# A change to a kernel

A Trainium2 kernel in raw Bass. Each change is traced through the code before it is run; then its result is given, and at the end why.

## The inputs

From the reference program:

~~~python
D_MODEL = 1024
BATCH = 1
SEQ = 256
DEPTH = 1
GRID_W = 64
CTX_LEN = 256
EPS = 1e-6
GLA_HEADS = 4
GLA_DK = 64
GLA_DV = 128
GLA_QK = GLA_HEADS * GLA_DK
GLA_V = GLA_HEADS * GLA_DV
GLA_RANK = 16
GLA_GATE_NORM = 16.0
GLA_CHUNK = 16
SSD_HEADDIM = 64
SSD_INNER = 512
SSD_HEADS = SSD_INNER // SSD_HEADDIM
SSD_GROUPS = 2
SSD_HEADS_PER_GROUP = SSD_HEADS // SSD_GROUPS
SSD_STATE = 128
SSD_CHUNK = 128
SSD_CONV_DIM = SSD_INNER + 2 * SSD_GROUPS * SSD_STATE
SSD_CONV_K = 3
MIX_WIDTH = GLA_V + SSD_INNER
IN_SPLITS = (GLA_QK, GLA_QK, GLA_V, GLA_V, GLA_RANK, SSD_INNER, SSD_CONV_DIM, SSD_HEADS)
IN_DIM = sum(IN_SPLITS)
IN_OFFSETS = tuple(int(o) for o in np.cumsum(IN_SPLITS)[:-1])
N_EXPERTS = 32
TOP_K = 4
D_FF = 1024
SWIGLU_LIMIT = 7.0
SWIGLU_ALPHA = 1.702
MOE_BLOCK = 256
kernel_name = "hybrid_gla_ssd_moe_prefix_dit"
~~~

The reference program's inputs, by name, type and shape:

~~~text
x: float32 [1, 256, 1024]
c: float32 [1, 1024]
ctx: float32 [1, 256, 1024]
c_ctx: float32 [1024]
w_mod: float32 [1, 1024, 6144]
b_mod: float32 [1, 6144]
norm1: float32 [1, 1024]
w_in: float32 [1, 1024, 3096]
gla_w_gk_up: float32 [1, 2, 16, 256]
gla_b_gk: float32 [1, 2, 256]
gla_norm: float32 [1, 128]
ssd_conv_w: float32 [1, 3, 3, 1024]
ssd_conv_b: float32 [1, 1024]
ssd_dt_bias: float32 [1, 2, 8]
ssd_A_log: float32 [1, 2, 8]
ssd_D: float32 [1, 8]
ssd_norm: float32 [1, 512]
w_out: float32 [1, 1024, 1024]
norm2: float32 [1, 1024]
w_router: float32 [1, 1024, 32]
b_router: float32 [1, 32]
w_gate_up: float32 [1, 32, 1024, 2048]
b_gate_up: float32 [1, 32, 2048]
w_down: float32 [1, 32, 1024, 1024]
b_down: float32 [1, 32, 1024]
final_norm: float32 [1024]
~~~

## The kernel

This version passes the check below. Parts that the changes do not touch are left out, as marked.

~~~python
from contextlib import ExitStack
import concourse.bass as bass
from concourse import mybir
F32 = mybir.dt.float32
I32 = mybir.dt.int32
ALU = mybir.AluOpType
ACT = mybir.ActivationFunctionType
AX = mybir.AxisListType
P = 128
D = 1024
KC = D // P
T = 256
TX = 256
NT = T // P
EPS = 1e-6
GH, DK, DV = 4, 64, 128
RANK = 16
GATE_NORM = 16.0
BLK = 64
NB = T // BLK
NPT = P // BLK
KNEAR, KV = NPT * P, NPT * (P + T)
CLAMP = 40.0
SH, HP, SG, NS = 8, 64, 2, 128
HPG = SH // SG
SI = SH * HP
GRID = 64
ROWS = T // GRID
NE = 32
FF = 1024
SLOTS = 64
NJ = NE + 15
FEW = 4
LIMIT, ALPHA = 7.0, 1.702
UNIT = 2048
N_SMALL = 11
NSLOT = 12
FSLOT = 10
N_MOD1, N_IN, N_MOD2, N_OUT = 8, 12, 16, 4
N_FRONT = N_MOD1 + N_IN + N_MOD2 + N_OUT
SPAN = 384
def bc(ap, shape):
    return ap.to_broadcast(shape)
def job_tables(nc, v, S, step, total, nblk, incl, job_no, w, JE, JQ, ints, ones):
    V = nc.vector
    TT, TS, STT = V.tensor_tensor, V.tensor_scalar, V.scalar_tensor_tensor
    n = NJ + 1
    step(TS(nblk, total, SLOTS + 0.5, 1.0, ALU.is_gt, ALU.add))
    for b in range(2, T // SLOTS):
        step.settle()
        step(STT(out=nblk, in0=total, scalar=b * SLOTS + 0.5, in1=nblk, op0=ALU.is_gt, op1=ALU.add))
    step.settle()
    step(V.tensor_tensor_scan(incl, bc(ones[:, 0:1], [P, NE]), nblk, 0.0, ALU.mult, ALU.add))
    step.settle()
    step(TS(ints[:, 2 * n:2 * n + NE], incl, -1.0, None, ALU.add))
    row = lambda ap: bc(ap.rearrange("p (a e) -> p a e", a=1), [P, n, NE])
    step(TT(w, row(incl), bc(job_no[:, 0:n].rearrange("p (i a) -> p i a", a=1), [P, n, NE]), ALU.is_le))
    step.settle()
    step(V.tensor_reduce(JE, w, AX.X, ALU.add))
    step.settle()
    step(TT(w, w, row(nblk), ALU.mult))
    step.settle()
    step(V.tensor_reduce(JQ, w, AX.X, ALU.add))
    step.settle()
    step(TT(JQ, job_no[:, 0:n], JQ, ALU.subtract))
    step.settle()
    step(TS(JQ, JQ, float(T // SLOTS - 1), None, ALU.min))
    step.settle()
    step(V.tensor_copy(ints[:, 0:n], JE))
    step.settle()
    V.tensor_copy(ints[:, n:2 * n], JQ).then_inc(S["job_tables"], 1)
def layer_kernel(nc, A, out):
    with ExitStack() as ctx:
        def sb(name, cols, parts=P, dt=F32):
            return ctx.enter_context(nc.sbuf_tensor(name, [parts, cols], dt))[:]
        def sem(name):
            return ctx.enter_context(nc.semaphore(name))
        ring = sb("ring", NSLOT * UNIT)
        bank = [ctx.enter_context(nc.psum_tensor(f"bank{i}", [P, 512], F32))[:] for i in range(8)]
        def slot(i):
            return ring[:, i * UNIT:(i + 1) * UNIT]
# ... lines 82 to 88 left out
        brows = hA[0:NE, 0:3072]
# ... lines 90 to 95 left out
        h2 = cB[:, 2048:4096].rearrange("p (t c) -> p t c", t=NT)
# ... lines 97 to 103 left out
        fB = sb("fB", 4096)
# ... lines 105 to 114 left out
        g1b, sh2b, w2b, g2b = (gB[:, 1024 * i:1024 * (i + 1)] for i in range(4))
# ... lines 116 to 119 left out
        x_tm = pB[:, 0:2048].rearrange("p (t c) -> p t c", t=2)
# ... lines 121 to 131 left out
        part_no = sb("part_no", SLOTS)
# ... lines 133 to 153 left out
        stat = sb("stat", 32)
# ... lines 155 to 159 left out
        RT, GT = (qv[1][:, i * 2 * (NE + 1):(i + 1) * 2 * (NE + 1)].rearrange("p (t j) -> p t j", t=2) for i in range(2))
        JE, JQ = kx[0][:, 0:NJ + 1], kx[0][:, P:P + NJ + 1]
# ... lines 162 to 165 left out
        cnt = fB[:, 3856:3952].rearrange("p (i e) -> p i e", i=3)
        S_j = fB[:, 2048:2176].rearrange("p (t s) -> p t s", t=2)
        SG_j = fB[:, 2176:2432].rearrange("p (t s) -> p t s", t=2)
        SGT = fB[:, 2432:2688].rearrange("p (t c) -> p t c", t=2)
# ... lines 170 to 175 left out
        job_sel = fB[0:NE, 3712:3776]
# ... lines 177 to 192 left out
        S = {n: sem(n) for n in names}
        class Steps:
            def __init__(self, eng, sm):
                self.eng, self.sm, self.n = eng, sm, 0
            def __call__(self, ins):
                self.n += 1
                ins.then_inc(self.sm, 1)
            def settle(self):
                self.eng.wait_ge(self.sm, self.n)
        MISC = (bank[2], bank[7])
        M_MODT, M_CB, M_B = 0, 1, 3
        M_ACOL = 4
        M_GLA = 5
        M_X = 13
        X_ORDER = (2, 3, 0, 1)
        M_ST = 17
        M_YOFF = 19
        M_ROWS = (23, 24, 25, 26, 29, 30, 31, 32)
        M_MIXT = (27, 28, 33, 34)
        M_H2T = 35
        def in_item_bank(i):
            return bank[3 + i % 2]
        def op_bank(r):
            return bank[(3, 4, 1, 0)[r]]
        def rb_bank(i):
            return bank[(3, 4, 1)[i % 3]]
        FM = [("gk", 0, True)] + [("xbc", m, m < 6) for m in range(8)] + [("k", 0, True), ("k", 1, True),
                                                                       ("q", 0, False), ("q", 1, False)]
        TM = [("dt", 0, 0), ("v", 0, 0), ("v", 0, 1), ("v", 1, 0), ("v", 1, 1),
              ("g", 0, 0), ("g", 1, 0), ("z", 0, 0), ("z", 1, 0)]
        U_IN = N_MOD1
        U_MOD2 = U_IN + N_IN
        U_OUT = U_MOD2 + N_MOD2
        def consumed(u):
            if u < U_IN:
                return S["mod1_used"], u + 1
            if u < U_IN + 6:
                return S["fm_done"], 2 * (u - U_IN) + 3
            if u < U_MOD2:
                return S["tm_done"], (3, 5, 6, 7, 8, 9)[u - U_IN - 6]
            if u < U_OUT:
                return S["mod2_used"], u - U_MOD2 + 1
            return S["op_done"], 4 if u < U_OUT + 2 else 8
        def front_slot(u):
            return slot(u % FSLOT)
        def await_unit(eng, u):
            eng.wait_ge(loaded[u % FSLOT], 16 * (u // FSLOT + 1))
        GU = A["w_gate_up"].rearrange("e (k p) f -> e k p f", p=P)
        DN = A["w_down"].rearrange("e (i k p) f -> e i p k f", p=P, k=2)
        block = ctx.enter_context(nc.Block())
        @block.sync
        def _(sp):
# ... lines 245 to 265 left out
            def expert_unit(i, gate_up, down):
                dst = slot(i)
                if i < KC:
                    sp.dma_start(dst, gate_up[i]).then_inc(loaded[i], 16)
                else:
                    sp.dma_start(dst.rearrange("p (k n) -> p k n", k=2), down[i - KC]).then_inc(loaded[i], 16)
# ... lines 272 to 277 left out
            def dyn(e):
                return (GU[bass.ds(e, 1)].rearrange("e k p f -> (e k) p f"),
                        DN[bass.ds(e, 1)].rearrange("e i p k f -> (e i) p k f"))
# ... lines 281 to 287 left out
            for t in range(NT):
                sp.wait_ge(S["out_ready"], t + 1)
                sp.dma_start(out[0, t * P:(t + 1) * P, :], x_tm[:, t, :]).then_inc(S["stored"], 16)
            sp.wait_ge(S["stored"], 16 * NT)
        @block.gpsimd
        def _(pool):
# ... lines 294 to 327 left out
            step.settle()
            nc.gpsimd.memset(stat, 0.0).then_inc(S["consts"], 1)
            for dst, src in small:
                pool.dma_start(dst, src).then_inc(S["small_in"], 16)
# ... lines 332 to 337 left out
            pool.wait_ge(S["o_done"], 2)
            pool.dma_start(wr, A["w_router"].rearrange("(k p) e -> p k e", p=P)).then_inc(S["late_in"], 16)
            pool.dma_start(n2row, A["norm2"].partition_broadcast(P)).then_inc(S["late_in"], 16)
            pool.dma_start(fnrow, A["final_norm"].partition_broadcast(P)).then_inc(S["late_in"], 16)
            pool.wait_ge(S["ydiag_done"], SH)
            pool.wait_ge(S["segm_ready"], 2 * SH)
            pool.dma_start(x_tm, A["x"].rearrange("(t p) c -> p t c", p=P)).then_inc(S["late_in"], 16)
            pool.dma_start(brows, A["b_moe"]).then_inc(S["late_in"], 16)
            pool.wait_ge(S["op_done"], 8)
            nc.gpsimd.iota(job_no, [[1, NJ + 1]], base=0, channel_multiplier=0,
                           allow_small_or_imprecise_dtypes=True).then_inc(S["slots_ready"], 1)
            nc.gpsimd.iota(slot_q.rearrange("p (q a s) -> p q a s", a=2, s=SLOTS), [[SLOTS, T // SLOTS], [0, 2], [1, SLOTS]],
                           base=0, channel_multiplier=0, allow_small_or_imprecise_dtypes=True).then_inc(S["slots_ready"], 1)
        @block.scalar
        def _(sc):
            step = Steps(sc, S["act"])
            A_ = nc.scalar.activation
# ... lines 355 to 358 left out
            for k in range(KC):
                A_(sq[k], hT[:, k, :], ACT.Square).then_inc(S["sq_ready"], 1)
            sc.wait_ge(S["rinv_ready"], 1)
            A_(rstd1, rstd1, ACT.Sqrt).then_inc(S["rstd_ready"], 1)
# ... lines 363 to 380 left out
            def conv_silu(m):
                n = T + TX if m < 6 else T
                sc.wait_ge(S["conv_ready"], m + 1)
                A_(conv[:, m, 0:n], conv[:, m, 0:n], ACT.Silu).then_inc(S["conv_act"], 1)
# ... lines 385 to 394 left out
            def tm_evac(i):
                kind, half, c = TM[i]
                b = in_item_bank(len(FM) + i)
                sc.wait_ge(S["tm_done"], i + 1)
                if kind == "dt":
                    A_(dtr, b[:, 0:4 * SH].rearrange("p (t h) -> p t h", t=4), ACT.Copy).then_inc(S["tm_evac"], 1)
                    return
                col = {"v": 0, "g": 512, "z": 1024}[kind] + 256 * half
                dst = (vx if c else vgz)[:, :, col:col + 256]
                A_(dst, b.rearrange("p (t c) -> p t c", t=2), ACT.Copy).then_inc(S["tm_evac"], 1)
# ... lines 405 to 411 left out
            def decay_exps(n):
# ... lines 413 to 419 left out
                if d == 0:
                    A_(qd[n], pre[:, n, 0, 1:T + 1], ACT.Exp, scale=up).then_inc(S["exp_ready"], 1)
                    A_(kx[b], pre[:, n, 1, 1:TX + 1], ACT.Exp, scale=-up,
                       bias=stat[:, 16 + n:17 + n]).then_inc(S["exp_ready"], 1)
                else:
                    A_(qd[n], pre[:, n, 0, 0:T], ACT.Exp, scale=-up,
                       bias=stat[:, 16 + n:17 + n]).then_inc(S["exp_ready"], 1)
                    A_(kx[b], pre[:, n, 1, 0:TX], ACT.Exp, scale=up).then_inc(S["exp_ready"], 1)
            def o_copy(c):
                sc.wait_ge(S["o_done"], c + 1)
                ov_ = o_sb.rearrange("p (t h v) -> p t h v", t=2, h=GH)
                for e in range(2):
                    src = bank[5 + e].rearrange("p (t c v) -> p t c v", t=2, c=2)[:, :, c, :]
                    A_(ov_[:, :, 2 * c + e, :], src, ACT.Copy).then_inc(S["o_copied"], 1)
# ... lines 434 to 454 left out
            for a in range(8):
                last = A_(sqout[:, a * DV:(a + 1) * DV], o_sb[:, a * DV:(a + 1) * DV], ACT.Square,
                          accum_out=stat[:, a:a + 1])
            last.then_inc(S["gla_sq"], 1)
            sc.wait_ge(S["gst"], 1)
            A_(stat[:, 0:8], stat[:, 0:8], ACT.Sqrt).then_inc(S["gsq"], 1)
            def mod_row(i):
                sc.wait_ge(S["misc_filled"], M_ROWS[i] + 1)
                sc.wait_ge(S["misc_read"], M_ROWS[i])
                A_(gB[:, 512 * i:512 * (i + 1)], MISC[M_ROWS[i] % 2], ACT.Identity,
                   bias=1.0 if i in (4, 5) else 0.0).then_inc(S["misc_read"], 1)
            def mix_t(half, t):
                m = M_MIXT[2 * half + t]
                sc.wait_ge(S["misc_filled"], m + 1)
                sc.wait_ge(S["misc_read"], m)
                A_(mixT[:, 4 * half:4 * half + 4, t * P:(t + 1) * P],
                   MISC[m % 2].rearrange("p (q c) -> p q c", q=4), ACT.Copy).then_inc(S["misc_read"], 1)
# ... lines 472 to 485 left out
            sc.wait_ge(S["sst"], 1)
            A_(stat[:, 8:12], stat[:, 8:12], ACT.Sqrt).then_inc(S["ssq"], 1)
            for i in range(4, 8):
                mod_row(i)
            mix_t(1, 0)
            mix_t(1, 1)
            def h2_t(t):
                for half in range(2):
                    m = M_H2T + 2 * t + half
                    sc.wait_ge(S["misc_filled"], m + 1)
                    sc.wait_ge(S["misc_read"], m)
                    A_(h2T[:, 4 * half:4 * half + 4, t * P:(t + 1) * P],
                       MISC[m % 2].rearrange("p (q c) -> p q c", q=4), ACT.Copy).then_inc(S["misc_read"], 1)
            for t in range(NT):
                sc.wait_ge(S["xnew_ready"], 2 * (t + 1))
                A_(fB[:, 2048:3072], x_tm[:, t, :], ACT.Square,
                   accum_out=stat[:, 20 + t:21 + t]).then_inc(S["nsq"], 1)
                sc.wait_ge(S["nst"], t + 1)
                A_(stat[:, 22 + t:23 + t], stat[:, 22 + t:23 + t], ACT.Sqrt).then_inc(S["nsq"], 1)
                if t == 0:
                    h2_t(0)
            h2_t(1)
            sc.wait_ge(S["ex_ready"], 1)
            A_(rt[3], rt[3], ACT.Exp).then_inc(S["ex_done"], 1)
            def job(j):
                sc.wait_ge(S["gm_ready"], j + 1)
                A_(sig, gm, ACT.Sigmoid, scale=ALPHA).then_inc(S["sig_ready"], 1)
# ... lines 513 to 524 left out
            for t in range(NT):
                sc.wait_ge(S["fsq"], t + 1)
                A_(h2[:, t, :], x_tm[:, t, :], ACT.Square, accum_out=stat[:, 24 + t:25 + t]).then_inc(S["fst"], 1)
            for t in range(NT):
                sc.wait_ge(S["fsq"], NT + t + 1)
                A_(stat[:, 26 + t:27 + t], stat[:, 26 + t:27 + t], ACT.Sqrt).then_inc(S["fst"], 1)
        @block.tensor
        def _(pe):
            mm = nc.tensor.matmul
            def misc_begin(i):
                if i >= 2:
                    pe.wait_ge(S["misc_read"], i - 1)
                return MISC[i % 2]
            def mod_unit(u, dst, k, used):
                await_unit(pe, u)
                w = front_slot(u)
                for g in range(4):
                    last = mm(dst[32 * g:32 * g + 32, :], cs[:, k, :], w[:, 512 * g:512 * (g + 1)],
                              start=(k == 0), stop=(k == KC - 1))
                last.then_inc(used, 1)
# ... lines 545 to 578 left out
            def fm_unit(a):
                fm_chunk(a)
                fm_chunk(a + 1)
# ... lines 582 to 651 left out
            def gla_scores(n):
# ... lines 653 to 655 left out
                for e in range(2):
                    rows = slice(64 * e, 64 * e + 64)
                    b = bank[e]
                    if n >= 1:
                        pe.wait_ge(S["pt_ready"], 2 * (n - 1) + e + 1)
                    elif e == 0:
                        pe.wait_ge(S["row1_ready"], 1)
# ... lines 663 to 691 left out
            def gla_out(c):
                pe.wait_ge(S["pt_ready"], 4 * (c + 1))
                pe.wait_ge(S["misc_read"], M_GLA + 4 * (c + 1))
                if c == 0:
# ... lines 696 to 708 left out
            def x_t(i):
                b = misc_begin(M_X + i)
                t = X_ORDER[i]
                for m in range(4):
                    last = nc.tensor.transpose(b[:, m * P:(m + 1) * P], conv[:, m, t * P:(t + 1) * P], ident)
                last.then_inc(S["misc_filled"], 1)
# ... lines 715 to 733 left out
                pe.wait_ge(S["xw_ready"], d + 1)
                for g in range(SG):
                    for t in range(2):
                        last = mm(b[:, 256 * g:256 * (g + 1)], b_tm[:, t, g, :], xw[:, t, d, 256 * g:256 * (g + 1)],
                                  start=(t == 0), stop=(t == 1))
                last.then_inc(S["misc_filled"], 1)
            for t in range(2):
                for d in range(2):
                    b = misc_begin(M_YOFF + 2 * t + d)
                    pe.wait_ge(S["misc_read"], M_ST + d + 1)
                    for g in range(SG):
                        last = mm(b[:, 256 * g:256 * (g + 1)], conv[:, 6 + g, t * P:(t + 1) * P],
                                  sS[:, d, 256 * g:256 * (g + 1)], start=True, stop=True)
                    last.then_inc(S["misc_filled"], 1)
            def row_sums(i):
                h, d = divmod(i, 2)
                b = rb_bank(i)
                if i >= 3:
                    pe.wait_ge(S["arg_ready"], i - 2)
                elif i == 0:
                    pe.wait_ge(S["tm_evac"], len(TM))
                tri = (upper, lower)[d]
                a = [bc(a_tm[:, t, d, h:h + 1], [P, P]) for t in range(2)]
                for t in range(2):
                    dst = b[:, t * P:(t + 1) * P]
                    both = t == 1 - d
                    last = mm(dst, a[t], tri, start=True, stop=not both)
                    if both:
                        last = mm(dst, a[1 - t], ones, start=False, stop=True)
                last.then_inc(S["rb_done"], 1)
            def ssd_out(h):
                pe.wait_ge(S["segm_ready"], 2 * h + 2)
                if h == 0:
                    pe.wait_ge(S["o_copied"], 4)
                for t in range(2):
                    dst = bank[5 + t][:, h * HP:(h + 1) * HP]
                    terms = [(0, 0, 0), (1, 0, 0), (1, 1, 1)] if t == 0 else [(0, 0, 1), (0, 1, 2), (1, 1, 2)]
                    for x, (d, jt, s) in enumerate(terms):
                        last = mm(dst, seg[(2 * h + d) % 4][:, s * P:(s + 1) * P], xdt[:, jt, d, h * HP:(h + 1) * HP],
                                  start=(x == 0), stop=(x == 2))
                last.then_inc(S["ydiag_done"], 1)
            pe.wait_ge(S["pt_ready"], 8)
            for i in range(3):
                row_sums(i)
            def mod_row(i):
                b = misc_begin(M_ROWS[i])
                pe.wait_ge(S["row2_ready"], i // 4 + 1)
                g = 32 * (i % 4)
                mm(b, ones[g:g + 1, :], modrow[g:g + 1, i // 4, :], start=True, stop=True
                   ).then_inc(S["misc_filled"], 1)
            def mix_t(half, t):
                b = misc_begin(M_MIXT[2 * half + t])
                pe.wait_ge(S["mix_ready"], half + 1)
                for q in range(4):
                    col = 512 + (4 * half + q) * P
                    last = nc.tensor.transpose(b[:, q * P:(q + 1) * P], vgz[:, t, col:col + P], ident)
                last.then_inc(S["misc_filled"], 1)
            for h in range(SH):
                for d in range(2):
                    m = 2 * h + d
                    if m == KC:
                        pe.wait_ge(S["row2_ready"], 1)
                    mod_unit(U_MOD2 + m, bank[0], m % KC, S["mod2_used"])
                for i in (2 * h + 3, 2 * h + 4):
                    if i < 2 * SH:
                        row_sums(i)
# ... lines 800 to 806 left out
            def out_proj(r, half):
                t, c = divmod(r, 2)
                for k in range(4 * half, 4 * half + 4):
                    await_unit(pe, U_OUT + k // 2)
                    w = front_slot(U_OUT + k // 2)[:, (k % 2) * 1024 + c * 512:(k % 2) * 1024 + c * 512 + 512]
                    last = mm(op_bank(r), mixT[:, k, t * P:(t + 1) * P], w, start=(k == 0), stop=(k == KC - 1),
                              skip_group_check=True)
                last.then_inc(S["op_done"], 1)
# ... lines 815 to 821 left out
                mod_row(i)
            mix_t(1, 0)
            mix_t(1, 1)
            pe.wait_ge(S["misc_read"], M_MIXT[3] + 1)
            for r in range(4):
                out_proj(r, 1)
            for t in range(2):
                for half in range(2):
                    b = misc_begin(M_H2T + 2 * t + half)
                    pe.wait_ge(S["h2_ready"], t + 1)
                    for q in range(4):
                        k = 4 * half + q
                        last = nc.tensor.transpose(b[:, q * P:(q + 1) * P], h2[:, t, k * P:(k + 1) * P], ident)
                    last.then_inc(S["misc_filled"], 1)
                pe.wait_ge(S["misc_read"], M_H2T + 2 * t + 2)
                for k in range(KC):
                    last = mm(bank[5][:, t * NE:(t + 1) * NE], h2T[:, k, t * P:(t + 1) * P], wr[:, k, :],
                              start=(k == 0), stop=(k == KC - 1))
                last.then_inc(S["log_done"], 1)
            b = bank[6]
            pe.wait_ge(S["sel_made"], 1)
            sel = rt[0]
            mm(b[:, 0:NE], s_upper, sel[:, 0, :], start=True, stop=True)
            mm(b[:, NE:2 * NE], s_upper, sel[:, 1, :], start=True, stop=False)
            mm(b[:, NE:2 * NE], ones, sel[:, 0, :], start=False, stop=True)
            mm(b[:, 2 * NE:3 * NE], ones, sel[:, 0, :], start=True, stop=False)
            mm(b[:, 2 * NE:3 * NE], ones, sel[:, 1, :], start=False, stop=True).then_inc(S["rank_done"], 1)
            def acc(t, half):
                return bank[4 + 2 * t + half]
            def gather(j):
                pe.wait_ge(S["s_ready"], j + 1)
                for k in range(KC):
                    for t in range(2):
                        last = mm(bank[3][:, k * SLOTS:(k + 1) * SLOTS], h2[:, t, k * P:(k + 1) * P], S_j[:, t, :],
                                  start=(t == 0), stop=(t == 1))
                last.then_inc(S["gather_done"], 1)
            gather(0)
            pe.wait_ge(S["late_in"], 80)
            def scatter(jobs, first=False, final=False):
                pe.wait_ge(S["y_ready"], jobs + 1)
                pe.wait_ge(S["sgt_ready"], jobs + 1)
                for t in range(2):
                    for half in range(2):
                        rows = slice(64 * half, 64 * half + 64)
                        last = mm(acc(t, half), SGT[rows, t, :], ysb[rows, :], start=first, stop=final,
                                  skip_group_check=True)
                return last
            def job(j, first=False):
                pe.wait_ge(S["sel_ready"], j + 1)
                for b, col in ((bank[0], 0), (bank[1], FF)):
                    for half in range(2):
                        mm(b[64 * half:64 * half + 64, :], job_sel, brows[:, col + 512 * half:col + 512 * half + 512],
                           start=True, stop=False)
                pe.wait_ge(S["xg_ready"], j + 1)
                e = 0 if first else pe.value_load(int_e(j), min_val=0, max_val=NE - 1)
                for k in range(KC):
                    pe.wait_ge(loaded[k], 16 * (e + 1 + N_FRONT // FSLOT))
                    w = slot(k)
                    for b, col in ((bank[0], 0), (bank[1], FF)):
                        for half in range(2):
                            last = mm(b[64 * half:64 * half + 64, :], xg[:, k, :],
                                      w[:, col + 512 * half:col + 512 * half + 512], start=False, stop=(k == KC - 1))
                    last.then_inc(S["moe_used"], 1)
                scatter(j, first).then_inc(S["scat_done"], 1)
                pe.wait_ge(S["sg_ready"], j + 1)
                for t in range(2):
                    last = nc.tensor.transpose(bank[2][:, t * P:(t + 1) * P], SG_j[:, t, :], ident)
                last.then_inc(S["sgt_done"], 1)
                pe.wait_ge(S["act_ready"], j + 1)
                for q in range(4):
                    last = nc.tensor.transpose(bank[0][:, q * P:(q + 1) * P], act[:, q * P:(q + 1) * P], ident)
                last.then_inc(S["actT_done"], 1)
                gather(j + 1)
                pe.wait_ge(S["sgt_ready"], j + 2)
                for half in range(2):
                    last = mm(bank[2][64 * half:64 * half + 64, :], job_sel,
                              brows[:, 2 * FF + 512 * half:2 * FF + 512 * half + 512], start=True, stop=False)
                last.then_inc(S["sel_used"], 1)
                pe.wait_ge(S["actT_ready"], j + 1)
                for c in range(KC):
                    s = KC + c // 2
                    if c % 2 == 0:
                        front = N_FRONT // FSLOT if s < FSLOT else 0
                        pe.wait_ge(loaded[s], 16 * (e + 1 + front))
                    hh, q = divmod(c, 4)
                    for half in range(2):
                        last = mm(bank[2][64 * half:64 * half + 64, :], actT[:, q, 64 * hh:64 * hh + 64],
                                  slot(s)[:, (c % 2) * 1024 + 512 * half:(c % 2) * 1024 + 512 * half + 512],
                                  start=False, stop=(c == KC - 1))
                    if c % 2 == 1:
                        last.then_inc(S["moe_used"], 1)
# ... lines 913 to 920 left out
            with pe.If(last > NE + FEW - 1):
                with pe.Fori(NE + FEW, NJ) as j:
                    with pe.If(last > j - 1):
                        job(j)
            scatter(last + 1, final=True).then_inc(S["moe_done"], 1)
        @block.vector
        def _(v):
            V = nc.vector
            step = Steps(v, S["dve"])
            TT, TS, STT = V.tensor_tensor, V.tensor_scalar, V.scalar_tensor_tensor
            def misc_wait(i):
                v.wait_ge(S["misc_filled"], i + 1)
                return MISC[i % 2]
            def misc_read(ins):
                ins.then_inc(S["misc_read"], 1)
            v.wait_ge(S["sq_summed"], KC)
            step(TS(rstd1, bank[1], 1.0 / D, EPS, ALU.mult, ALU.add))
            step.settle()
            V.reciprocal(rstd1, rstd1).then_inc(S["rinv_ready"], 1)
            v.wait_ge(S["rstd_ready"], 1)
            TT(hT, hT, bc(rstd1.rearrange("p (a t) -> p a t", a=1), [P, KC, T + TX]), ALU.mult).then_inc(S["xh_ready"], 1)
# ... lines 942 to 1042 left out
            def mults(n):
                c, d = divmod(n, 2)
                b = n % 2
                v.wait_ge(S["exp_ready"], 4 * (n + 1))
                kn = k_fm[:, c, 0:P] if d == 0 else k_fm[:, c, P:2 * P]
                near = kv[n][:, 0:KNEAR].rearrange("p (b j) -> p b j", b=NPT)
                far = kv[n][:, KNEAR:KV].rearrange("p (b j) -> p b j", b=NPT)
                step(TT(near, near, bc(kn.rearrange("p (a j) -> p a j", a=1), [P, NPT, P]), ALU.mult))
                step(TT(far, far, bc(k_fm[:, c, 0:T].rearrange("p (a j) -> p a j", a=1), [P, NPT, T]), ALU.mult))
                step(TT(qv[b], qv[b], q_fm[:, c, :], ALU.mult))
                step(TT(qd[n], qd[n], q_fm[:, c, :], ALU.mult))
                TT(kx[b], kx[b], k_fm[:, c, T:T + TX], ALU.mult).then_inc(S["kvmul_ready"], 1)
            def scores(n):
                c, d = divmod(n, 2)
                if n == 0:
                    v.wait_ge(S["kvarg_ready"], 1)
                if n >= 2:
                    v.wait_ge(S["o_done"], 1)
                for e in range(2):
                    v.wait_ge(S["score_done"], 2 * n + e + 1)
                    TT(pt[:, d, e, :], bank[e][:, 0:SPAN], mask[d], ALU.mult).then_inc(S["pt_ready"], 1)
                misc_read(V.tensor_copy(kxT, misc_wait(M_GLA + 2 * n)[:, 0:256]))
                misc_read(V.tensor_copy(gS[:, d, :], misc_wait(M_GLA + 2 * n + 1)[:, 0:DV]))
            args(0)
            v.wait_ge(S["negA_ready"], 1)
# ... lines 1068 to 1073 left out
            step.settle()
            TS(a_tm, a_tm, -1.0, None, ALU.mult).then_inc(S["dt_exp"], 1)
            args(1)
            for g in range(SG):
# ... lines 1078 to 1106 left out
                    if t == 0:
                        step(last)
                last.then_inc(S["xw_ready"], 1)
            for i in range(2, 4):
                misc_read(V.tensor_copy(xs_tm[:, X_ORDER[i], :], misc_wait(M_X + i)))
            v.wait_ge(S["misc_read"], M_X + 4)
            v.wait_ge(S["gla_sq"], 1)
            step(TS(stat[:, 0:8], stat[:, 0:8], 1.0 / DV, EPS, ALU.mult, ALU.add))
            step.settle()
            V.reciprocal(stat[:, 0:8], stat[:, 0:8]).then_inc(S["gst"], 1)
            for d in range(2):
                for t in range(2):
                    step(TT(hp(xdt[:, t, d, :]), hp(xs_tm[:, t, :]),
                            bc(dta[:, t, d, :].rearrange("p (h q) -> p h q", q=1), [P, SH, HP]), ALU.mult))
            ya = y_acc.rearrange("p (t c) -> p t c", t=2)
            for t in range(2):
                step(TT(hp(ya[:, t, :]), hp(xs_tm[:, t, :]),
                        bc(d_row.rearrange("p (h q) -> p h q", q=1), [P, SH, HP]), ALU.mult))
            for d in range(2):
                misc_read(V.tensor_copy(sS[:, d, :], misc_wait(M_ST + d)))
            v.wait_ge(S["xw_ready"], 2)
            ytmp = hA[:, 0:512]
            for t in range(2):
                for d in range(2):
                    b = misc_wait(M_YOFF + 2 * t + d)
                    v.wait_ge(S["misc_read"], M_YOFF + 2 * t + d)
                    step.settle()
# ... lines 1134 to 1153 left out
            def seg_mult(i):
                h, d = divmod(i, 2)
                v.wait_ge(S["segexp_ready"], i + 1)
                TT(seg[i % 4], seg[i % 4], cbm[:, d, h // HPG, :], ALU.mult).then_inc(S["segm_ready"], 1)
            v.wait_ge(S["o_done"], 2)
            seg_arg(0)
            for i in range(2 * SH):
# ... lines 1161 to 1163 left out
                if i == 4:
                    v.wait_ge(S["gsq"], 1)
                    v.wait_ge(S["silu_ready"], 1)
                    for a in range(8):
                        o = o_sb[:, a * DV:(a + 1) * DV]
                        step(STT(out=o, in0=o, scalar=stat[:, a:a + 1], in1=gnrow, op0=ALU.mult, op1=ALU.mult))
                if i == 6:
                    step.settle()
                    gv = vgz[:, :, 512:1024]
                    TT(gv, gv, o_sb.rearrange("p (t c) -> p t c", t=2), ALU.mult).then_inc(S["mix_ready"], 1)
                if i == 7:
                    v.wait_ge(S["mr"], 64)
                    v.wait_ge(S["mod2_used"], KC)
                    TT(modrow[:, 0, :], bank[0], modrow[:, 0, :], ALU.add).then_inc(S["row2_ready"], 1)
            v.wait_ge(S["segm_ready"], 2 * SH)
            v.wait_ge(S["mod2_used"], 2 * KC)
            TT(modrow[:, 1, :], bank[0], modrow[:, 1, :], ALU.add).then_inc(S["row2_ready"], 1)
            v.wait_ge(S["ydiag_done"], SH)
# ... lines 1182 to 1188 left out
            step.settle()
            V.reciprocal(stat[:, 8:12], stat[:, 8:12]).then_inc(S["sst"], 1)
            v.wait_ge(S["ssq"], 1)
            v.wait_ge(S["sn_in"], 16)
# ... lines 1193 to 1197 left out
            last.then_inc(S["mix_ready"], 1)
            v.wait_ge(S["late_in"], 80)
            v.wait_ge(S["misc_read"], M_ROWS[5] + 1)
            step(TT(w2b, w2b, n2row, ALU.mult))
            step(V.memset(RT, -1.0))
            step(V.memset(GT, 0.0))
            for t in range(2):
                for half in range(2):
                    r = 2 * t + half
                    v.wait_ge(S["op_done"], 5 + r)
                    cols = slice(512 * half, 512 * half + 512)
                    tm_ = fB[:, 3072 + 512 * half:3584 + 512 * half] if t else fB[:, cols]
                    TT(tm_, op_bank(r), g1b[:, cols], ALU.mult).then_inc(S["op_read"], 1)
                    v.wait_ge(S["op_read"], r + 1)
                    TT(x_tm[:, t, cols], x_tm[:, t, cols], tm_, ALU.add).then_inc(S["xnew_ready"], 1)
                v.wait_ge(S["nsq"], 2 * t + 1)
                st = stat[:, 22 + t:23 + t]
                step(TS(st, stat[:, 20 + t:21 + t], 1.0 / D, EPS, ALU.mult, ALU.add))
                step.settle()
                V.reciprocal(st, st).then_inc(S["nst"], 1)
                v.wait_ge(S["nsq"], 2 * t + 2)
                step(STT(out=h2[:, t, :], in0=x_tm[:, t, :], scalar=st, in1=w2b, op0=ALU.mult, op1=ALU.mult))
                step.settle()
                TT(h2[:, t, :], h2[:, t, :], sh2b, ALU.add).then_inc(S["h2_ready"], 1)
                if t == 0:
                    v.wait_ge(S["misc_read"], M_ROWS[7] + 1)
                    V.memset(ysb, 0.0).then_inc(S["y_ready"], 1)
            v.wait_ge(S["log_done"], 2)
            b = bank[5][:, 0:2 * NE].rearrange("p (t e) -> p t e", t=2)
            step(TT(lg, b, bc(brrow.rearrange("p (a e) -> p a e", a=1), [P, 2, NE]), ALU.add))
            step.settle()
            for t in range(2):
                step(V.max(top8[:, t, :], lg[:, t, :]))
            step.settle()
            sel, eq, ce, ex = rt
            for t in range(2):
                m4 = top8[:, t, 3:4]
                step(TS(sel[:, t, :], lg[:, t, :], m4, None, ALU.is_gt))
                step(TS(eq[:, t, :], lg[:, t, :], m4, None, ALU.is_equal))
            step.settle()
# ... lines 1238 to 1250 left out
            step.settle()
            TT(sel, sel, eq, ALU.add).then_inc(S["sel_made"], 1)
            v.wait_ge(S["sel_made"], 1)
            v.wait_ge(S["ex_done"], 1)
            step(TT(ex, ex, sel, ALU.mult))
            step.settle()
            step(V.tensor_reduce(stat[:, 28:30], ex, AX.X, ALU.add))
            step.settle()
            step(V.reciprocal(stat[:, 28:30], stat[:, 28:30]))
            step.settle()
            for t in range(2):
                step(TS(GT[:, t, 0:NE], ex[:, t, :], stat[:, 28 + t:29 + t], None, ALU.mult))
            v.wait_ge(S["rank_done"], 1)
            b = bank[6][:, 0:3 * NE].rearrange("p (i e) -> p i e", i=3)
            step(V.tensor_copy(cnt, b))
            step.settle()
            step(STT(out=eq, in0=cnt[:, 0:2, :], scalar=1.0, in1=sel, op0=ALU.add, op1=ALU.mult))
            step.settle()
            step(TS(RT[:, :, 0:NE], eq, -1.0, None, ALU.add))
            step.settle()
            def select_tokens(slots, own):
                for t in range(2):
                    last = TS(S_j[:, t, :], slots, own[:, t, :], None, ALU.is_equal)
                last.then_inc(S["s_ready"], 1)
            def select_gates(slots2, own, gate):
                for t in range(2):
                    last = TS(SG_j[:, t, :], slots2, own[:, t, :], gate[:, t, :], ALU.is_equal, ALU.mult)
                last.then_inc(S["sg_ready"], 1)
            def select_expert(j):
                TS(job_sel, part_no[0:NE, :], JE[0:NE, bass.ds(j, 1)], None, ALU.is_equal).then_inc(S["sel_ready"], 1)
            def xg_copy(j):
                v.wait_ge(S["gather_done"], j + 1)
                V.tensor_copy(xg.rearrange("p k s -> p (k s)"), bank[3]).then_inc(S["xg_ready"], 1)
            def job(j):
                v.wait_ge(S["gather_done"], j + 1)
                e = v.value_load(int_e(j + 1), min_val=0, max_val=NE)
                q = v.value_load(int_q(j + 1), min_val=0, max_val=T // SLOTS - 1)
                select_tokens(slot_q[:, bass.ds(q * (2 * SLOTS), SLOTS)], RT[:, :, bass.ds(e, 1)])
                v.wait_ge(S["moe_used"], NSLOT * j + KC)
                TS(gm, bank[0], LIMIT, None, ALU.min).then_inc(S["gm_ready"], 1)
                TS(act, bank[1], LIMIT, -LIMIT, ALU.min, ALU.max).then_inc(S["up_read"], 1)
                v.wait_ge(S["up_read"], 2 * j + 1)
                v.wait_ge(S["gm_ready"], j + 1)
                STT(out=act, in0=act, scalar=1.0, in1=gm, op0=ALU.add, op1=ALU.mult).then_inc(S["up_read"], 1)
                v.wait_ge(S["up_read"], 2 * j + 2)
                v.wait_ge(S["sig_ready"], j + 1)
                TT(act, act, sig, ALU.mult).then_inc(S["act_ready"], 1)
                v.wait_ge(S["sgt_done"], j + 1)
                v.wait_ge(S["scat_done"], j + 1)
                V.tensor_copy(SGT, bank[2][:, 0:256].rearrange("p (t c) -> p t c", t=2)).then_inc(S["sgt_ready"], 1)
                v.wait_ge(S["actT_done"], j + 1)
                V.tensor_copy(actT, bank[0].rearrange("p (q c) -> p q c", q=4)).then_inc(S["actT_ready"], 1)
                xg_copy(j + 1)
                select_gates(slot_q[:, bass.ds(q * (2 * SLOTS), 2 * SLOTS)], RT[:, :, bass.ds(e, 1)], GT[:, :, bass.ds(e, 1)])
                v.wait_ge(S["sel_used"], j + 1)
                select_expert(j + 1)
                v.wait_ge(S["moe_used"], NSLOT * (j + 1))
                V.tensor_copy(ysb, bank[2]).then_inc(S["y_ready"], 1)
            select_tokens(slot_no[:, 0:SLOTS], RT[:, :, 0:1])
            TS(job_sel, part_no[0:NE, :], 0.0, None, ALU.is_equal).then_inc(S["sel_ready"], 1)
            select_gates(slot_no, RT[:, :, 0:1], GT[:, :, 0:1])
            V.memset(SGT, 0.0).then_inc(S["sgt_ready"], 1)
            xg_copy(0)
            v.wait_ge(S["slots_ready"], 2)
            job_tables(nc, v, S, step, cnt[:, 2, :], cnt[:, 0, :], cnt[:, 1, :], job_no, jobs_w, JE, JQ, ints, ones)
            v.wait_ge(S["job_tables"], 1)
            job(0)
            with v.Fori(1, NE) as j:
                job(j)
            last = v.value_load(int_last(NE - 1), min_val=NE - 1, max_val=NJ - 1)
            with v.Fori(NE, NE + FEW) as j:
# ... lines 1322 to 1328 left out
            for t in range(NT):
# ... lines 1330 to 1333 left out
                step.settle()
                TT(x_tm[:, t, :], x_tm[:, t, :], fB[:, 1024 * t:1024 * (t + 1)], ALU.add).then_inc(S["fsq"], 1)
            for t in range(NT):
                v.wait_ge(S["fst"], t + 1)
                st = stat[:, 26 + t:27 + t]
                step(TS(st, stat[:, 24 + t:25 + t], 1.0 / D, EPS, ALU.mult, ALU.add))
                step.settle()
                V.reciprocal(st, st).then_inc(S["fsq"], 1)
            for t in range(NT):
                v.wait_ge(S["fst"], NT + t + 1)
                STT(out=x_tm[:, t, :], in0=x_tm[:, t, :], scalar=stat[:, 26 + t:27 + t], in1=fnrow, op0=ALU.mult,
                    op1=ALU.mult).then_inc(S["out_ready"], 1)
def kernel(**inputs):
# ... lines 1347 to 1386 left out
    for name, a in arr.items():
        a = np.ascontiguousarray(a)
        arrays[f"in_{name}"] = a
        A[name] = nc.dram_tensor(f"in_{name}", a.shape, mybir.dt.from_np(a.dtype), kind="ExternalInput").ap()
    out = nc.dram_tensor("out_0", (1, T, D), F32, kind="ExternalOutput").ap()
# ... lines 1392 to 1394 left out
~~~

## The check

Each version is built for the chip and then run in the instruction-level simulator with its race detector on. The run must end, and the outputs must be finite and agree with the reference within bounds. A version can fail by a data race, a semaphore race, a deadlock, NaN or inf, wrong values, a read of memory that it has not written, or a refusal by the build. The simulator fills memory that was never written with NaN and refuses most reads of bytes that still belong to an earlier tile.

## Change 1, to the kernel above

~~~diff
--- before.py
+++ after.py
@@ -497,9 +497,11 @@
                     A_(h2T[:, 4 * half:4 * half + 4, t * P:(t + 1) * P],
                        MISC[m % 2].rearrange("p (q c) -> p q c", q=4), ACT.Copy).then_inc(S["misc_read"], 1)
             for t in range(NT):
-                sc.wait_ge(S["xnew_ready"], 2 * (t + 1))
-                A_(fB[:, 2048:3072], x_tm[:, t, :], ACT.Square,
-                   accum_out=stat[:, 20 + t:21 + t]).then_inc(S["nsq"], 1)
+                for half in range(2):
+                    sc.wait_ge(S["xnew_ready"], 2 * t + half + 1)
+                    c = slice(512 * half, 512 * half + 512)
+                    A_(fB[:, 2048 + 512 * half:2560 + 512 * half], x_tm[:, t, c], ACT.Square,
+                       accum_out=stat[:, 20 + t + 4 * half:21 + t + 4 * half]).then_inc(S["nsq"], 1)
                 sc.wait_ge(S["nst"], t + 1)
                 A_(stat[:, 22 + t:23 + t], stat[:, 22 + t:23 + t], ACT.Sqrt).then_inc(S["nsq"], 1)
                 if t == 0:
@@ -737,6 +739,9 @@
                         last = mm(b[:, 256 * g:256 * (g + 1)], b_tm[:, t, g, :], xw[:, t, d, 256 * g:256 * (g + 1)],
                                   start=(t == 0), stop=(t == 1))
                 last.then_inc(S["misc_filled"], 1)
+            pe.wait_ge(S["pt_ready"], 8)
+            for m in range(4):
+                mod_unit(U_MOD2 + m, bank[0], m, S["mod2_used"])
             for t in range(2):
                 for d in range(2):
                     b = misc_begin(M_YOFF + 2 * t + d)
@@ -772,7 +777,6 @@
                         last = mm(dst, seg[(2 * h + d) % 4][:, s * P:(s + 1) * P], xdt[:, jt, d, h * HP:(h + 1) * HP],
                                   start=(x == 0), stop=(x == 2))
                 last.then_inc(S["ydiag_done"], 1)
-            pe.wait_ge(S["pt_ready"], 8)
             for i in range(3):
                 row_sums(i)
             def mod_row(i):
@@ -789,8 +793,7 @@
                     last = nc.tensor.transpose(b[:, q * P:(q + 1) * P], vgz[:, t, col:col + P], ident)
                 last.then_inc(S["misc_filled"], 1)
             for h in range(SH):
-                for d in range(2):
-                    m = 2 * h + d
+                for m in range(2 * h + 4, min(2 * h + 6, 2 * KC)):
                     if m == KC:
                         pe.wait_ge(S["row2_ready"], 1)
                     mod_unit(U_MOD2 + m, bank[0], m % KC, S["mod2_used"])
@@ -825,10 +828,16 @@
             pe.wait_ge(S["misc_read"], M_MIXT[3] + 1)
             for r in range(4):
                 out_proj(r, 1)
+            def gate_up_bias(j):
+                pe.wait_ge(S["sel_ready"], j + 1)
+                for b, col in ((bank[0], 0), (bank[1], FF)):
+                    for half in range(2):
+                        mm(b[64 * half:64 * half + 64, :], job_sel, brows[:, col + 512 * half:col + 512 * half + 512],
+                           start=True, stop=False)
             for t in range(2):
                 for half in range(2):
                     b = misc_begin(M_H2T + 2 * t + half)
-                    pe.wait_ge(S["h2_ready"], t + 1)
+                    pe.wait_ge(S["h2_ready"], 2 * t + half + 1)
                     for q in range(4):
                         k = 4 * half + q
                         last = nc.tensor.transpose(b[:, q * P:(q + 1) * P], h2[:, t, k * P:(k + 1) * P], ident)
@@ -838,6 +847,8 @@
                     last = mm(bank[5][:, t * NE:(t + 1) * NE], h2T[:, k, t * P:(t + 1) * P], wr[:, k, :],
                               start=(k == 0), stop=(k == KC - 1))
                 last.then_inc(S["log_done"], 1)
+            pe.wait_ge(S["late_in"], 80)
+            gate_up_bias(0)
             b = bank[6]
             pe.wait_ge(S["sel_made"], 1)
             sel = rt[0]
@@ -856,7 +867,6 @@
                                   start=(t == 0), stop=(t == 1))
                 last.then_inc(S["gather_done"], 1)
             gather(0)
-            pe.wait_ge(S["late_in"], 80)
             def scatter(jobs, first=False, final=False):
                 pe.wait_ge(S["y_ready"], jobs + 1)
                 pe.wait_ge(S["sgt_ready"], jobs + 1)
@@ -867,11 +877,8 @@
                                   skip_group_check=True)
                 return last
             def job(j, first=False):
-                pe.wait_ge(S["sel_ready"], j + 1)
-                for b, col in ((bank[0], 0), (bank[1], FF)):
-                    for half in range(2):
-                        mm(b[64 * half:64 * half + 64, :], job_sel, brows[:, col + 512 * half:col + 512 * half + 512],
-                           start=True, stop=False)
+                if not first:
+                    gate_up_bias(j)
                 pe.wait_ge(S["xg_ready"], j + 1)
                 e = 0 if first else pe.value_load(int_e(j), min_val=0, max_val=NE - 1)
                 for k in range(KC):
@@ -1110,10 +1117,6 @@
             for i in range(2, 4):
                 misc_read(V.tensor_copy(xs_tm[:, X_ORDER[i], :], misc_wait(M_X + i)))
             v.wait_ge(S["misc_read"], M_X + 4)
-            v.wait_ge(S["gla_sq"], 1)
-            step(TS(stat[:, 0:8], stat[:, 0:8], 1.0 / DV, EPS, ALU.mult, ALU.add))
-            step.settle()
-            V.reciprocal(stat[:, 0:8], stat[:, 0:8]).then_inc(S["gst"], 1)
             for d in range(2):
                 for t in range(2):
                     step(TT(hp(xdt[:, t, d, :]), hp(xs_tm[:, t, :]),
@@ -1124,6 +1127,10 @@
                         bc(d_row.rearrange("p (h q) -> p h q", q=1), [P, SH, HP]), ALU.mult))
             for d in range(2):
                 misc_read(V.tensor_copy(sS[:, d, :], misc_wait(M_ST + d)))
+            v.wait_ge(S["gla_sq"], 1)
+            step(TS(stat[:, 0:8], stat[:, 0:8], 1.0 / DV, EPS, ALU.mult, ALU.add))
+            step.settle()
+            V.reciprocal(stat[:, 0:8], stat[:, 0:8]).then_inc(S["gst"], 1)
             v.wait_ge(S["xw_ready"], 2)
             ytmp = hA[:, 0:512]
             for t in range(2):
@@ -1171,7 +1178,7 @@
                     step.settle()
                     gv = vgz[:, :, 512:1024]
                     TT(gv, gv, o_sb.rearrange("p (t c) -> p t c", t=2), ALU.mult).then_inc(S["mix_ready"], 1)
-                if i == 7:
+                if i == 3:
                     v.wait_ge(S["mr"], 64)
                     v.wait_ge(S["mod2_used"], KC)
                     TT(modrow[:, 0, :], bank[0], modrow[:, 0, :], ALU.add).then_inc(S["row2_ready"], 1)
@@ -1210,18 +1217,25 @@
                     TT(tm_, op_bank(r), g1b[:, cols], ALU.mult).then_inc(S["op_read"], 1)
                     v.wait_ge(S["op_read"], r + 1)
                     TT(x_tm[:, t, cols], x_tm[:, t, cols], tm_, ALU.add).then_inc(S["xnew_ready"], 1)
-                v.wait_ge(S["nsq"], 2 * t + 1)
                 st = stat[:, 22 + t:23 + t]
+                v.wait_ge(S["nsq"], 3 * t + 1)
                 step(TS(st, stat[:, 20 + t:21 + t], 1.0 / D, EPS, ALU.mult, ALU.add))
+                v.wait_ge(S["nsq"], 3 * t + 2)
+                step.settle()
+                step(STT(out=st, in0=stat[:, 24 + t:25 + t], scalar=1.0 / D, in1=st, op0=ALU.mult, op1=ALU.add))
                 step.settle()
                 V.reciprocal(st, st).then_inc(S["nst"], 1)
-                v.wait_ge(S["nsq"], 2 * t + 2)
-                step(STT(out=h2[:, t, :], in0=x_tm[:, t, :], scalar=st, in1=w2b, op0=ALU.mult, op1=ALU.mult))
+                v.wait_ge(S["nsq"], 3 * t + 3)
+                halves = [slice(512 * half, 512 * half + 512) for half in range(2)]
+                for c in halves:
+                    step(STT(out=h2[:, t, c], in0=x_tm[:, t, c], scalar=st, in1=w2b[:, c], op0=ALU.mult, op1=ALU.mult))
                 step.settle()
-                TT(h2[:, t, :], h2[:, t, :], sh2b, ALU.add).then_inc(S["h2_ready"], 1)
+                for c in halves:
+                    TT(h2[:, t, c], h2[:, t, c], sh2b[:, c], ALU.add).then_inc(S["h2_ready"], 1)
                 if t == 0:
                     v.wait_ge(S["misc_read"], M_ROWS[7] + 1)
                     V.memset(ysb, 0.0).then_inc(S["y_ready"], 1)
+                    TS(job_sel, part_no[0:NE, :], 0.0, None, ALU.is_equal).then_inc(S["sel_ready"], 1)
             v.wait_ge(S["log_done"], 2)
             b = bank[5][:, 0:2 * NE].rearrange("p (t e) -> p t e", t=2)
             step(TT(lg, b, bc(brrow.rearrange("p (a e) -> p a e", a=1), [P, 2, NE]), ALU.add))
@@ -1262,9 +1276,7 @@
                 step(TS(GT[:, t, 0:NE], ex[:, t, :], stat[:, 28 + t:29 + t], None, ALU.mult))
             v.wait_ge(S["rank_done"], 1)
             b = bank[6][:, 0:3 * NE].rearrange("p (i e) -> p i e", i=3)
-            step(V.tensor_copy(cnt, b))
-            step.settle()
-            step(STT(out=eq, in0=cnt[:, 0:2, :], scalar=1.0, in1=sel, op0=ALU.add, op1=ALU.mult))
+            step(STT(out=eq, in0=b[:, 0:2, :], scalar=1.0, in1=sel, op0=ALU.add, op1=ALU.mult))
             step.settle()
             step(TS(RT[:, :, 0:NE], eq, -1.0, None, ALU.add))
             step.settle()
@@ -1307,7 +1319,7 @@
                 v.wait_ge(S["moe_used"], NSLOT * (j + 1))
                 V.tensor_copy(ysb, bank[2]).then_inc(S["y_ready"], 1)
             select_tokens(slot_no[:, 0:SLOTS], RT[:, :, 0:1])
-            TS(job_sel, part_no[0:NE, :], 0.0, None, ALU.is_equal).then_inc(S["sel_ready"], 1)
+            step(V.tensor_copy(cnt[:, 2, :], b[:, 2, :]))
             select_gates(slot_no, RT[:, :, 0:1], GT[:, :, 0:1])
             V.memset(SGT, 0.0).then_inc(S["sgt_ready"], 1)
             xg_copy(0)
~~~

### Trace

1. Hunks in order.
 - ACT: the norm-2 Square is split into halves. It touches `fB[:, 2048:3072]`, `stat` columns 20, 21, 24, 25, and `nsq` at three increments per t.
 - PE: `pt_ready` 8 and four `mod_unit`s on bank 0 move ahead of the M_YOFF matmuls. The later loop starts at m = 4.
 - PE: `gate_up_bias` is split out. Bias 0 is issued after the logits, `late_in` 80 moves up, and `h2_ready` counts halves.
 - DVE: the `gst` block moves after the sS copies.
 - DVE: `row2_ready` 1 moves from i = 7 to i = 3.
 - DVE: the norm-2 block follows the new counts, and the first `job_sel` write moves into the t == 0 arm.
 - DVE: `cnt` is no longer copied whole. The STT reads bank 6 directly, and `step(V.tensor_copy(cnt[:, 2, :], b[:, 2, :]))` stands where `job_sel` was made.

2. Counts of `nsq`. For t = 0 ACT gives 1 and 2 (squares) and 3 (Sqrt). For t = 1 it gives 4, 5, 6. DVE waits for 3t+1, 3t+2, 3t+3, that is 1, 2, 3 and 4, 5, 6. ACT waits `xnew_ready` 2t+half+1, so 1, 2, 3, 4, and DVE increments it once per (t, half). Half 0 reads x_tm columns 0:512 while DVE writes 512:1024, which is disjoint. The counts agree.

3. Columns 24 and 25: are they still wanted when the final norm writes them? The second-half sums are read by the STT before `nst`. The final Square writes 24+t through `accum_out` only after `fsq`, which DVE raises after the whole expert loop. The passing code gives each accumulator column one use, while 24 and 25 now get two. The printed calls carry no request to add to the old column, and the Trainium skill (ScalarE activation tables) describes the sum as formed along the free dimension in the engine's accumulator. No failure is shown here.

4. The STT into `st`: TS writes st, then `v.wait_ge(S["nsq"], 3 * t + 2)` and `step.settle()` come before the STT reads it, and another settle precedes the reciprocal. The halves of h2 are settled before the adds. `h2_ready` runs 1 to 4, and PE waits 2t+half+1 for columns 512*half onward, which are exactly k = 4*half to 4*half+3. This closes.

5. Early mod units. Bank 0 was last read by the score product, and `pe.wait_ge(S["pt_ready"], 8)` covers all eight. Units 20 to 23 go in slots 0 to 3 after units 10 to 13, whose consumption is earlier PE work. `row_sums` loses its own wait but stays behind the same one in PE order. Trips: h = 0 does m = 4, 5; h = 1 does 6, 7; h = 2 does 8, 9; h = 6 does 14...

   With 2h+4 at h = 5 the range is 14, 15; at h = 6 it is range(16, 16), empty. Total 4 + 12 = 16, as needed.

6. Deadlock at i = 3? DVE waits `mod2_used` 8, reached on PE in h = 1. Before that PE needs `arg_ready` 1 and 2 for `row_sums(3)` and `row_sums(4)`, plus `segm_ready` 2 if `ssd_out(0)` is among left-out lines 800 to 806. Trips up to i = 2 supply those on the printed ordering. `seg_arg` and lines 1161 to 1163 are partly left out. PE's m == 8 then waits `row2_ready` 1, which DVE raises with no later PE work needed. No cycle is visible.

7. The `gst` move. DVE now waits M_ST fills first. PE fills them after `xw_ready`, which DVE raised earlier, and neither fill needs ACT's `gsq`. No cycle in the printed lines.

8. Bias 0 on banks 0 and 1. `op_bank(2)` is bank 1 and `op_bank(3)` is bank 0. Their DVE reads precede x_tm of t = 1, hence `h2_ready` 4, which PE has met. The moved `late_in` 80 guards `brows`. The banks are free.

9. The operand of that bias. `job_sel = fB[0:NE, 3712:3776]` is now written at t == 0. At t = 1, half = 1 the line `tm_ = fB[:, 3072 + 512 * half:3584 + 512 * half]` gives fB 3584:4096, which contains 3712:3776. So `TT(tm_, op_bank(r), g1b[:, cols], ALU.mult)` overwrites the one-hot. PE reads job_sel after `h2_ready` 4, hence after that overwrite. Nothing rewrites job_sel until `select_expert(1)`. The gate/up bias and the down bias of job 0 use finite residual products as selector. It is an ordered access but wrong data: a certain value fault, as far as b_moe is not zero.

10. Is step 9 also a race? job_sel and tm_ are both DVE writes. Between them stands `v.wait_ge(S["op_read"], 3)`, met by a DVE instruction issued after the job_sel write. The Trainium skill states that the VectorE queue is strict FIFO, and the passing code itself relies on the last of two TS carrying the increment. PE's read is ordered by h2_ready. So this one shows as values rather than as a race.

11. `STT(out=eq, in0=b[:, 0:2, :], ..., in1=sel)`: one PSUM input, one SBUF input, fp32, after `rank_done`. Legal for VectorE.

12. `cnt[:, 2, :]`. The writer is now `step(V.tensor_copy(cnt[:, 2, :], b[:, 2, :]))`. The first reader is in `job_tables`: `step(TS(nblk, total, SLOTS + 0.5, 1.0, ALU.is_gt, ALU.add))` with total = `cnt[:, 2, :]`. What waits lie between?
 - `select_gates`: two TS, increment `sg_ready`, no wait.
 - memset SGT: increment, no wait.
 - `xg_copy(0)`: waits `gather_done` 1. PE's `gather(0)` waits `s_ready` 1, raised by `select_tokens`, which is issued before the copy.
 - `v.wait_ge(S["slots_ready"], 2)`: raised by the Pool iotas after `op_done` 8.
 
 None of these is raised by the copy or by a later DVE instruction. The first `step.settle()` in `job_tables` comes after the TS has read total. In the old code the copy was followed directly by settle.

13. Does a same-engine read need that wait? The Trainium skill's VectorE page says that the drain between operations does not make a same-engine read-after-write safe and wants a semaphore, though it also measured that one intervening DVE operation removes the stale read. Here four stand between, so the silicon and the simulated value would probably be right. A happens-before detector sees no semaphore edge. The kernel settles every other such pair, even across other instructions: `v.wait_ge(S["gm_ready"], j + 1)` follows two DVE issues after gm. So the pair is unordered for the detector.

14. Weighing. Two faults: the unordered write and read of `cnt[:, 2, :]`, met during the run before job 0, and the clobbered job_sel, visible only when outputs are compared. The first is on every schedule, as no wait covers it. The forecast is a reported data race, with wrong values as the fallback if the detector excuses same-engine pairs.

Verdict before the run: it fails with a data race (chance of passing: 4 in 100).

### Result

The version failed with a data race.

~~~text
RaceCondition: Single-core race (core 0)
READ(fB) without proper synchronization with prior op WRITE(fB) which is DVE instruction #359, but this READ is only synchronized with DVE instructions through #358.
Prior Instruction I-2781 : DVE TensorCopy out=[dt.float32@fB_set+3920:[[4096, 128], [1, 32]]] in=[dt.float32@bank6_set+64:[[512, 128], [1, 32]]]  update:S[dve]++1
Current Instruction I-2788 : DVE TensorScalarPtr wait:S[slots_ready]>=2 out=[dt.float32@fB_set+3856:[[4096, 128], [1, 32]]] in=[dt.float32@fB_set+3920:[[4096, 128], [1, 32]], 64.5, 1] op0=AluOpType.is_gt reverse0=False op1=AluOpType.add reverse1=False apply_transpose=False is_tensor_scalar_addr=False is_scalar_tensor_tensor=False is_tensor_tensor_scan=False negate_second_output=False  update:S[dve]++1
~~~

## Trying a fix

Steps 12 and 13 found it: instruction #359, I-2781, writes `cnt[:, 2, :]`; I-2788 reads it covered only through #358. It needs a settle before `job_tables`. Step 9's clobbered `job_sel` also needs mending: write it after the t loop, past both `tm_` halves, before bias 0.

~~~diff
--- before.py
+++ after.py
@@ -1236,5 +1236,5 @@
                     v.wait_ge(S["misc_read"], M_ROWS[7] + 1)
                     V.memset(ysb, 0.0).then_inc(S["y_ready"], 1)
-                    TS(job_sel, part_no[0:NE, :], 0.0, None, ALU.is_equal).then_inc(S["sel_ready"], 1)
+            TS(job_sel, part_no[0:NE, :], 0.0, None, ALU.is_equal).then_inc(S["sel_ready"], 1)
             v.wait_ge(S["log_done"], 2)
             b = bank[5][:, 0:2 * NE].rearrange("p (t e) -> p t e", t=2)
@@ -1325,4 +1325,5 @@
             xg_copy(0)
             v.wait_ge(S["slots_ready"], 2)
+            step.settle()
             job_tables(nc, v, S, step, cnt[:, 2, :], cnt[:, 0, :], cnt[:, 1, :], job_no, jobs_w, JE, JQ, ints, ones)
             v.wait_ge(S["job_tables"], 1)
~~~

The settle counts the copy's own increment, so the first read of `total` follows it. The moved `job_sel` write follows `nsq` 5, hence the last reads of `tm_`, and still raises `sel_ready` to 1 without needing later PE work. Remaining risks are a left-out tile that overlaps columns 3712:3776 during routing, and the second use of `stat` columns 24 and 25. Both look small. Chance of passing: 84 in 100.

The patched version passed the check.

The run confirms that the patched version passes the check; it was not run on a chip. The patch cures the race with a wait on the copy's own increment. It also mends `job_sel`, though neither hunk was run alone. The first bias now also waits for the second token tile's `h2` work on the Vector engine, which it already followed through `h2_ready` 4. A settle directly after the copy would serve too.

## Why change 1 failed

The deciding rule, from the message and the VectorE page of the Trainium skill: on the Vector engine a same-engine read after write needs a wait or an explicit drain. In the kernel before the change, `step.settle()` stood directly after the copy of `cnt`.

On a chip the page measured that one intervening DVE operation removed the stale read, and four stand here. The stale read is therefore unlikely and mainly the checker objects; not run on a chip.

The trace in hindsight. Steps 12 and 13 decided it: no wait between copy and read covers the copy.

Step 13 is false in "follows two DVE issues after gm": only one DVE instruction, the TS into `act`, is issued between the write of `gm` and that wait. Its "The kernel settles every other such pair" rests on left-out lines. Step 5's "h = 6 does 14..." is a slip that its next line corrects: m = 14 and 15 fall at h = 5.

The second fault, step 9, is real by arithmetic: 3712:3776 lies inside 3584:4096. The patched version does not have it, since `job_sel` is written after the t loop. Its wrong values were never observed, because the race stopped the run first.

The patched version keeps the doubled use of columns 24 and 25 (step 3), the i == 3 order (step 6, partly on left-out lines) and the moved `gst` block (step 7), so the simulator accepts all three.

To carry over. When a copy is moved away from the `settle` that followed it, list every wait up to the first same-engine read and check that one is met by that copy, by a later compute instruction of the engine, or by another engine's work that waited for one of these, or that an explicit drain stands between. When a small tile's write is moved earlier, check its columns against scratch written in between.
